# A change to a kernel

A Trainium2 kernel in Tile for eight cores. Each change is traced through the code before it is run; then its result is given, and at the end why.

## The inputs

From the reference program:

~~~python
D_MODEL = 1024
BATCH = 1
SEQ = 1024
DEPTH = 2
NSA_HEADS = 8
NSA_KV_GROUPS = 2
NSA_HPG = NSA_HEADS // NSA_KV_GROUPS
NSA_HEAD_DIM = 64
NSA_WIDTH = NSA_HEADS * NSA_HEAD_DIM
NSA_KV_WIDTH = NSA_KV_GROUPS * NSA_HEAD_DIM
NSA_N_KV = 6
CMP_BLOCK = 32
CMP_STRIDE = 16
SEL_BLOCK = 64
SEL_TOP_N = 16
WINDOW = 512
NSA_QBLOCK = 64
POOL_WINDOWS = (2, 4, 8, 16)
POOL_GROUPS = len(POOL_WINDOWS)
POOL_WIDTH = D_MODEL - NSA_WIDTH
POOL_GROUP_DIM = POOL_WIDTH // POOL_GROUPS
A_IN = NSA_WIDTH + NSA_N_KV * NSA_KV_WIDTH + 3 * NSA_HEADS + POOL_WIDTH
GLA_HEADS = 4
GLA_KEY_WIDTH = D_MODEL // 2
GLA_VAL_WIDTH = D_MODEL
GLA_DK = GLA_KEY_WIDTH // GLA_HEADS
GLA_DV = GLA_VAL_WIDTH // GLA_HEADS
GLA_GATE_RANK = 16
GLA_TAU = 16.0
GLA_CHUNK = 64
C_IN = 2 * GLA_KEY_WIDTH + 2 * GLA_VAL_WIDTH + GLA_GATE_RANK
D_FF = 4 * D_MODEL
N_EVEN = (DEPTH + 1) // 2
N_ODD = DEPTH // 2
ALPHA = (2 * DEPTH) ** 0.25
BETA = (8 * DEPTH) ** -0.25
LN_EPS = 1e-5
MASK_VALUE = -1e30
def setup_float32(seed: int = 0) -> dict:
    key = jax.random.key(0)
    ks = jax.random.split(key, 24)
    def nrm(k, shape, scale):
        return jax.random.normal(k, shape, jnp.float32) * scale
    DH = NSA_HEAD_DIM
    return {
        "x": nrm(ks[0], (BATCH, SEQ, D_MODEL), 1.0),
        "a_w_in": nrm(ks[1], (N_EVEN, D_MODEL, A_IN), D_MODEL ** -0.5),
        "a_cmp_pos": nrm(ks[2], (N_EVEN, 2, CMP_BLOCK, DH), 0.1),
        "a_cmp_w1": nrm(ks[3], (N_EVEN, 2, CMP_BLOCK * DH, DH), (CMP_BLOCK * DH) ** -0.5),
        "a_cmp_b1": nrm(ks[4], (N_EVEN, 2, DH), 0.02),
        "a_cmp_w2": nrm(ks[5], (N_EVEN, 2, DH, DH), DH ** -0.5),
        "a_pool_w": nrm(ks[6], (N_EVEN, POOL_GROUPS, POOL_GROUP_DIM, POOL_GROUP_DIM), POOL_GROUP_DIM ** -0.5),
        "a_pool_scale": 1.0 + nrm(ks[7], (N_EVEN, POOL_WIDTH), 0.1),
        "a_w_out": nrm(ks[8], (N_EVEN, D_MODEL, D_MODEL), BETA * D_MODEL ** -0.5),
        "c_w_in": nrm(ks[9], (N_ODD, D_MODEL, C_IN), D_MODEL ** -0.5),
        "c_gate_w2": nrm(ks[10], (N_ODD, GLA_GATE_RANK, GLA_KEY_WIDTH), GLA_GATE_RANK ** -0.5),
        "c_gate_b": nrm(ks[11], (N_ODD, GLA_KEY_WIDTH), 0.1),
        "c_norm_g": 1.0 + nrm(ks[12], (N_ODD, GLA_DV), 0.1),
        "c_w_out": nrm(ks[13], (N_ODD, D_MODEL, D_MODEL), BETA * D_MODEL ** -0.5),
        "ln1_g": 1.0 + nrm(ks[14], (DEPTH, D_MODEL), 0.05),
        "ln1_b": nrm(ks[15], (DEPTH, D_MODEL), 0.02),
        "ln2_g": 1.0 + nrm(ks[16], (DEPTH, D_MODEL), 0.05),
        "ln2_b": nrm(ks[17], (DEPTH, D_MODEL), 0.02),
        "mlp_w1": nrm(ks[18], (DEPTH, D_MODEL, D_FF), D_MODEL ** -0.5),
        "mlp_w2": nrm(ks[19], (DEPTH, D_FF, D_MODEL), BETA * D_FF ** -0.5),
    }
def setup_float32(seed=0):
    import zlib
    import numpy as np
    out = dict(_drawn_inputs(seed))
    spreads = {}
    factors = {'a_cmp_pos': 8.0, 'a_cmp_b1': 24.772, 'c_gate_b': 5.588, 'c_norm_g': 2.812}
    for name, (base, spread) in spreads.items():
        noise = np.random.default_rng([zlib.crc32(name.encode()), seed]).standard_normal(out[name].shape)
        drawn = base * np.exp(spread * noise) if base else spread * noise
        out[name] = __import__('jax').numpy.asarray(drawn.astype(out[name].dtype))
    for name, factor in factors.items():
        out[name] = (out[name] * factor).astype(out[name].dtype)
    return out
def setup_inputs():
    return {k: jnp.asarray(v).astype(jnp.bfloat16) for k, v in setup_float32(0).items()}
~~~

## The kernel

This version passes the check below.

~~~python
import numpy as np
import ml_dtypes
import concourse.bass as bass
from concourse import mybir
from concourse.libnrt import PhysicalAddress, get_dma_mask_from_physical, logical_to_physical_core_id
ACT = mybir.ActivationFunctionType
OP = mybir.AluOpType
AX = mybir.AxisListType
BF = mybir.dt.bfloat16
F32 = mybir.dt.float32
NEG = -1e30
ALPHA = 4.0 ** 0.25
EPS = 1e-5
NR2 = 5
POOLW = (2, 4, 8, 16)
G8 = [list(range(8))]
def input_shard_spec():
    return {
        "a_pool_w": (None, ("core_a", "core_b"), None, "hbm"),
        "a_pool_scale": (None, ("core_a", "core_b", "hbm")),
    }
def _consts():
    i = np.arange(128)
    eye = np.eye(128)
    cmask = np.where(i[None, :] <= i[:, None], 0.0, NEG)
    wmask = np.where(i[None, :] > i[:, None], 0.0, NEG)
    t = np.arange(1024)
    c = np.arange(128)
    ok = (16 * c[None, :] + 31 <= t[:, None]) & (c[None, :] < 63)
    cm = np.where(ok, 0.0, NEG)
    cmn = cm[:, :64].reshape(8, 128, 64).transpose(1, 0, 2).reshape(128, 512)
    big = np.concatenate([eye, cmask, cmask.T, wmask, wmask.T, cmn, cm.T], axis=1)
    bands = np.zeros((4, 128, 3, 128))
    for g, w in enumerate(POOLW):
        d = i[None, :] - i[:, None]
        bands[g, :, 0] = np.where((d + 128) < w, 1.0 / w, 0.0)
        inw = (d >= 0) & (d < w)
        bands[g, :, 1] = np.where(inw, 1.0 / w, 0.0) - eye
        bands[g, :, 2] = np.where(inw, 1.0 / np.minimum(i[None, :] + 1, w), 0.0) - eye
    bf = ml_dtypes.bfloat16
    same = (i[:, None] // 64) == (i[None, :] // 64)
    tri_b = np.where(same & (i[:, None] <= i[None, :]), -1.0 / 16, 0.0)
    tri_l = np.where(i[:, None] > i[None, :], -1.0 / 16, 0.0)
    caus = np.where(i[:, None] <= i[None, :], 1.0, 0.0)
    f = np.concatenate([tri_b, tri_l, caus], axis=1).astype(np.float32)
    return big.astype(bf), bands.reshape(512, 384).astype(bf), f
def kernel(tc, ins, outs):
    nc = tc.nc
    big_np, bands_np, f_np = _consts()
    big_d = nc.inline_tensor(big_np, name="cbig")
    bands_d = nc.inline_tensor(bands_np, name="cbands")
    f_d = nc.inline_tensor(f_np, name="cf32")
    pid = nc.sync.partition_id()
    V, S, T, P = nc.vector, nc.scalar, nc.tensor, nc.gpsimd
    x = ins["x"][0]
    awin = ins["a_w_in"][0]
    sync_dep = mybir.DependencyInfo(mybir.DependencyClass.Sync, mybir.DependencyReason.DATA)
    E = mybir.EngineType
    S.preload_act_table_set("natural_log_exp_and_others")
    with tc.sbuf_pool(name="ps_", bufs=1) as cst, \
            tc.sbuf_pool(name="act", bufs=1) as sb, \
            tc.sbuf_pool(name="ring", bufs=10) as ring, \
            tc.psum_pool(name="psb", bufs=4) as psb:
        psw_cm = tc.psum_pool(name="psw", bufs=2)
        psw = psw_cm.__enter__()
        def bank(dt=F32):
            if dt == BF:
                return psb.tile([128, 1024], BF, name="bank", tag="bank")
            return psb.tile([128, 512], F32, name="bank", tag="bank")
        def wide():
            return psw.tile([128, 1024], F32, name="wide", tag="wide")
        def exchange(dst, src, **kw):
            with tc.collective(replica_groups=G8, shared_outs=[dst], sems=1) as cc:
                (recv,) = cc.sems
                inc = cc.remote_dma_broadcast_einops(dst, src, remote_sem=recv, **kw)
                cc.wait_inc(recv, inc, acquire=[dst])
                return cc.last_trigger
        asb_cm = tc.sbuf_pool(name="asb", bufs=1)
        asb = asb_cm.__enter__()
        wr = awin.rearrange("(k p) c -> p k c", p=128)
        wkv = asb.tile([128, 8, 768], BF, name="wkv")
        wq = asb.tile([128, 8, 512], BF, name="wq")
        wgu = asb.tile([128, 8, 536], BF, name="wgu")
        msk = asb.tile([128, 2176], BF, name="msk")
        nc.sync.dma_start(out=wkv[:, :, 0:384], in_=wr[:, :, 512:896])
        nc.sync.dma_start(out=msk[:, 0:640], in_=big_d[:, 0:640])
        xown = cst.tile([128, 1024], BF, name="xown")
        nc.sync.dma_start(out=xown[:], in_=x[bass.ds(pid * 128, 128), :])
        nc.sync.dma_start(out=wkv[:, :, 384:768], in_=wr[:, :, 896:1280])
        nc.sync.dma_start(out=wq[:], in_=wr[:, :, 0:512])
        nc.sync.dma_start(out=wgu[:, :, 0:280], in_=wr[:, :, 1280:1560])
        nc.sync.dma_start(out=wgu[:, :, 280:536], in_=wr[:, :, 1560:1816])
        wb = asb.tile([128, 32, 128], BF, name="wb")
        P.memset(wb[0:64, :, 64:128], 0.0)
        P.memset(wb[64:128, :, 0:64], 0.0)
        for j in range(2):
            js = slice(j * 64, (j + 1) * 64)
            nc.sync.dma_start(out=wb[js, :, js], in_=ins["a_cmp_w1"][0, j].rearrange("(s d) o -> d s o", d=64))
        big = cst.tile([128, 128], BF, name="big")
        eye = big[:]
        cmask = msk[:, 128:256]
        cmaskT = msk[:, 256:384]
        wmask = msk[:, 384:512]
        wmaskT = msk[:, 512:640]
        cmn = msk[:, 640:1152].rearrange("p (i c) -> p i c", i=8)
        cmt = msk[:, 1152:2176]
        V.tensor_copy(big[:], msk[:, 0:128])
        vt = cst.tile([68, 128], BF, name="vt")
        V.memset(vt[:], 0.0)
        pos = asb.tile([32, 2, 64], BF, name="pos")
        nc.sync.dma_start(out=pos[:], in_=ins["a_cmp_pos"][0].rearrange("j s d -> s j d"))
        bsc = asb.tile([128, 2], BF, name="bsc")
        nc.sync.dma_start(out=bsc[:, 0:1], in_=ins["a_cmp_b1"][0].rearrange("j (o e) -> (j o) e", e=1))
        nc.sync.dma_start(out=bsc[64:128, 1:2], in_=ins["a_pool_scale"][0].rearrange("(o e) -> o e", e=1))
        cw2 = asb.tile([128, 128], BF, name="cw2")
        P.memset(cw2[:], 0.0)
        bands = asb.tile([128, 3, 128], BF, name="bands")
        pw = asb.tile([128, 128], BF, name="pw")
        P.memset(pw[:, 0:64], 0.0)
        fc = cst.tile([128, 384], F32, name="fc")
        cwa = cst.tile([128, 8, 16], BF, name="cwa")
        cwin = ins["c_w_in"][0].rearrange("(k p) c -> p k c", p=128)
        gw2 = cst.tile([128, 512], BF, name="gw2")
        P.memset(gw2[:], 0.0)
        def second_loads():
            res = [
                nc.sync.dma_start(out=bands[:].rearrange("p a b -> p (a b)"),
                                  in_=bands_d[bass.ds(pid // 2 * 128, 128), :]),
                nc.sync.dma_start(out=pw[:, 64:128], in_=ins["a_pool_w"][0, 0]),
            ]
            for j in range(2):
                js = slice(j * 64, (j + 1) * 64)
                res.append(nc.sync.dma_start(out=cw2[js, js], in_=ins["a_cmp_w2"][0, j]))
            res.append(nc.sync.dma_start(out=msk[:, 640:2176], in_=big_d[:, 640:2176]))
            for i in res:
                tc.add_manual_dep(i.ins, trig.ins.name, sync_dep, reason="exchange first")
        def late_loads():
            for n, nm in enumerate(("ln1_g", "ln1_b", "ln2_g", "ln2_b")):
                nc.sync.dma_start(out=vt[n * 16:(n + 1) * 16, :],
                                  in_=ins[nm][:, :].rearrange("i (k p) -> (i k) p", p=128))
            nc.sync.dma_start(out=vt[66:68, :],
                              in_=ins["c_norm_g"][:, :].rearrange("a (k p) -> (a k) p", p=128))
            nc.sync.dma_start(out=fc[:], in_=f_d[:, :])
            nc.sync.dma_start(out=cwa[:], in_=cwin[:, :, 3072:3088])
            nc.sync.dma_start(out=gw2[0:16, :], in_=ins["c_gate_w2"][0])
            nc.sync.dma_start(out=gw2[16:17, :], in_=ins["c_gate_b"][:, :])
        epst = cst.tile([128, 2], F32, name="epst")
        V.memset(epst[:, 0:1], EPS / ALPHA ** 2)
        V.memset(epst[:, 1:2], EPS)
        F = 776
        snd = asb.tile([128, 8, F], BF, name="snd")
        rcv = asb.tile([128, 8, F], BF, name="rcv")
        P.memset(snd[64:128, :, 0:256], 1.0)
        P.memset(snd[64:128, :, 384:512], 0.0)
        P.memset(snd[:, :, 576:577], 1.0)
        P.memset(snd[:, :, 641:642], 1.0)
        P.memset(snd[:, :, 773:776], 0.0)
        xoT = asb.tile([128, 8, 128], BF, name="xoT")
        for n in range(2):
            xps = bank(BF)
            for k in range(4):
                T.transpose(xps[:, k * 128:(k + 1) * 128], xown[:, n * 512 + k * 128:n * 512 + (k + 1) * 128], eye)
            (V.tensor_copy if n else S.copy)(xoT[:, n * 4:n * 4 + 4, :],
                                             xps[:, 0:512].rearrange("p (k t) -> p k t", k=4))
        def projT(w, cols):
            p = bank()
            for m, c0 in enumerate(cols):
                for k in range(8):
                    T.matmul(p[:, m * 128:(m + 1) * 128], w[:, k, c0:c0 + 128], xoT[:, k, :],
                             start=(k == 0), stop=(k == 7))
            return p
        def dup(eng, out, src, shape):
            src = src.unsqueeze(1).to_broadcast(shape)
            (eng.copy if eng is S else eng.tensor_copy)(out, src)
        for cols, places, eng in (((0, 128), ((0, 256), (64, 256)), S), ((256, 512), ((0, 0), (0, 128)), V)):
            kvp = projT(wkv, cols)
            for m, (lo, c0) in enumerate(places):
                for g in range(2):
                    dup(eng, snd[lo:lo + 64, g * 4:g * 4 + 4, c0:c0 + 128],
                        kvp[g * 64:(g + 1) * 64, m * 128:(m + 1) * 128], [64, 4, 128])
        vp = bank()
        for m, c0 in enumerate((384, 640)):
            for k in range(8):
                T.matmul(vp[:, m * 128:(m + 1) * 128], xoT[:, k, :], wkv[:, k, c0:c0 + 128],
                         start=(k == 0), stop=(k == 7))
        for m, c0 in enumerate((512, 577)):
            for g in range(2):
                dup(S, snd[:, g * 4:g * 4 + 4, c0:c0 + 64],
                    vp[:, m * 128 + g * 64:m * 128 + g * 64 + 64], [128, 4, 64])
        qp = projT(wq, (0, 128, 256, 384))
        q4 = qp[:].rearrange("p (m t) -> p m t", m=4)
        V.tensor_scalar(snd[0:64, 0:8:2, 384:512], q4[0:64], 0.125, None, op0=OP.mult)
        V.tensor_scalar(snd[0:64, 1:8:2, 384:512], q4[64:128], 0.125, None, op0=OP.mult)
        for n in range(2):
            upj = bank()
            c0, w = (0, 280) if n == 0 else (280, 256)
            for k in range(8):
                T.matmul(upj[:, 0:w], xoT[:, k, :], wgu[:, k, c0:c0 + w], start=(k == 0), stop=(k == 7))
            if n == 0:
                S.copy(snd[:, :, 770:773], upj[:, 0:24].rearrange("p (s e) -> p s e", s=8))
            u4 = upj[:, w - 256:w].rearrange("p (g c) -> p g c", g=2)
            (V.tensor_copy if n else S.copy)(
                snd[:, n * 4:n * 4 + 4, 642:770].rearrange("p (g e) c -> p g e c", g=2),
                u4.unsqueeze(2).to_broadcast([128, 2, 2, 128]))
        trig = exchange(rcv[:], snd[:], rearrange="R p S f -> S p R f")
        rd = []
        gate = [trig, 3]
        def rdma(dst, src):
            i = nc.sync.dma_start(out=dst, in_=src)
            n = len(rd)
            if gate[1] > 0:
                gate[1] -= 1
                tc.add_manual_dep(i.ins, gate[0].ins.name, sync_dep, reason="exchange first")
            if n >= 3:
                tc.add_manual_dep(i.ins, rd[n - 3].ins.name, sync_dep, reason="few loads in flight")
            rd.append(i)
        second_loads()
        pools = [ring] * 10
        taken = [0]
        def slot():
            p = pools[taken[0] % len(pools)]
            taken[0] += 1
            return p.tile([128, 4096], BF, name="rw", tag="rw")
        def rload(k, src):
            t = slot()
            v = t[:].rearrange("p (k c) -> p k c", k=k)
            for n in range(2):
                ks = slice(n * k // 2, (n + 1) * k // 2)
                rdma(v[:, ks], src[:, ks])
            return v
        aw = ins["a_w_out"][0]
        def load_wo():
            res = []
            for n in range(2):
                cs = slice(n * 512, (n + 1) * 512)
                v = slot()[:].rearrange("p (k c) -> p k c", k=8)
                rdma(v[0:64], aw[0:512, cs].rearrange("(r p) c -> p r c", p=64))
                rdma(v[64:128], aw[512:1024, cs].rearrange("(r p) c -> p r c", p=64))
                res.append(v)
            return res
        def load_mlp(l, cs):
            w1 = ins["mlp_w1"][l].rearrange("(k p) c -> p k c", p=128)
            w2 = ins["mlp_w2"][l].rearrange("(m k p) c -> m p k c", p=128, k=4)
            res = []
            for c in cs:
                a = rload(8, w1[:, :, c * 512:(c + 1) * 512])
                b = rload(4, w2[c])
                res.append((a, b))
            return res
        def load_cw(n):
            return rload(8, cwin[:, :, n * 512:(n + 1) * 512])
        wo = load_wo()
        mlp0 = load_mlp(0, range(1))
        late_loads()
        mlp0 += load_mlp(0, range(1, 2))
        posT = asb.tile([128, 32], BF, name="posT")
        bias1 = asb.tile([128, 1], F32, name="bias1")
        psc = asb.tile([128, 1], F32, name="psc")
        pps = bank(BF)
        T.transpose(pps[:, 0:32], pos[:].rearrange("s j d -> s (j d)"), eye[0:32, 0:32])
        V.tensor_copy(posT[:], pps[:, 0:32])
        cp2 = bank()
        for s in range(32):
            T.matmul(cp2[:, 0:1], wb[:, s, :], posT[:, s:s + 1], start=(s == 0), stop=(s == 31))
        V.tensor_tensor(bias1[:], cp2[:, 0:1], bsc[:, 0:1], op=OP.add)
        V.tensor_scalar(psc[64:128], bsc[64:128, 1:2], 1.0 / ALPHA, None, op0=OP.mult)
        vT = cst.tile([128, 68], F32, name="vT")
        vTa = cst.tile([128, 68], F32, name="vTa")
        def vectors():
            vps = bank(BF)
            T.transpose(vps[:, 0:68], vt[:], eye[0:68, 0:68])
            V.tensor_copy(vT[:], vps[:, 0:68])
            V.tensor_scalar(vTa[:], vT[:], 1.0 / ALPHA, None, op0=OP.mult)
        qd = asb.tile([128, 3, 8, 128], BF, name="qd")
        nm = asb.tile([128, 3, 8], F32, name="nm")
        def row_max(i):
            qz = rcv[:, i, 384:512]
            groups = [(0, 1)] if i < 4 else [(0,), (1,)]
            for bs in groups:
                sn = wide()
                for n, b in enumerate(bs):
                    j0 = 0 if b == 0 else max(0, i - 4)
                    nt = i - j0 + 1
                    for t0 in range(0, nt, 4):
                        t1 = min(nt, t0 + 4)
                        far = b == 1 and t0 == 0 and i >= 4
                        o = sn[:, n * 512 + t0 * 128:n * 512 + t1 * 128]
                        T.matmul(o, qz, rcv[:, j0 + t0:j0 + t1, b * 128:b * 128 + 128],
                                 start=True, stop=not (far or t1 == nt))
                        if far:
                            T.matmul(o[:, 0:128], eye, wmask, start=False, stop=True)
                        if t1 == nt:
                            T.matmul(o[:, (t1 - t0 - 1) * 128:(t1 - t0) * 128], eye, cmask, start=False, stop=True)
                if len(bs) == 2:
                    V.tensor_reduce(nm[:, 0:2, i], sn[:].rearrange("p (b c) -> p b c", b=2)[:, :, 0:nt * 128],
                                    axis=AX.X, op=OP.max, negate=True)
                else:
                    V.tensor_reduce(nm[:, bs[0], i:i + 1], sn[:, 0:nt * 128], axis=AX.X, op=OP.max, negate=True)
                yield
        def max_diag(g, engines):
            cs = slice(g * 2, g * 2 + 2)
            for h in range(2):
                hs = slice(h * 64, h * 64 + 64)
                engines[h].tensor_tensor(
                    qd[64:128, 0:2, cs, hs], eye[hs, hs].unsqueeze(1).unsqueeze(1).to_broadcast([64, 2, 2, 64]),
                    nm[hs, 0:2, cs].unsqueeze(3).to_broadcast([64, 2, 2, 64]), op=OP.mult)
        def max_cmp_diag():
            for h in range(2):
                hs = slice(h * 64, h * 64 + 64)
                (P if h else V).tensor_tensor(qd[64:128, 2, :, hs], eye[hs, hs].unsqueeze(1).to_broadcast([64, 8, 64]),
                                nm[hs, 2, :].unsqueeze(2).to_broadcast([64, 8, 64]), op=OP.mult)
        gates = asb.tile([128, 8, 3], F32, name="gates")
        gel = asb.tile([128, 128], BF, name="gel")
        P.memset(gel[:], 0.0)
        kC = asb.tile([128, 128], BF, name="kC")
        P.memset(kC[64:128, :], 1.0)
        vc = asb.tile([128, 65], BF, name="vc")
        P.memset(vc[:, 64:65], 1.0)
        h1 = asb.tile([128, 64], F32, name="h1")
        h2 = asb.tile([128, 64], F32, name="h2")
        def gate_values():
            P.tensor_scalar(gates[:], rcv[:, :, 770:773], -1.0, 40.0, op0=OP.mult, op1=OP.min)
            for func, kw in ((ACT.Exp, {}), (ACT.Ln, {"bias": 1.0}), (ACT.Exp, {"scale": -1.0})):
                S.activation(gates[:], gates[:], func, **kw)
        def compress():
            cp = bank()
            for s in range(32):
                cb_ = (s // 16) * 64
                T.matmul(cp[:, cb_:cb_ + 64], wb[:, s, :], rcv[:, :, 256 + s % 16:384:16], start=(s % 16 == 0),
                         stop=(s % 16 == 15))
            hv, h2v = h1[:, 0:63], h2[:, 0:63]
            V.tensor_scalar(hv, cp[:, 0:63], bias1[:], None, op0=OP.add)
            V.tensor_tensor(hv, hv, cp[:, 65:128], op=OP.add)
            P.tensor_tensor(h2v, hv, hv, op=OP.mult)
            P.tensor_scalar(h2v, h2v, 0.044715, 1.0, op0=OP.mult, op1=OP.add)
            P.tensor_tensor(h2v, h2v, hv, op=OP.mult)
            P.tensor_scalar(h2v, h2v, -2 * 0.7978845608028654, 40.0, op0=OP.mult, op1=OP.min)
            yield
            for func, kw in ((ACT.Exp, {}), (ACT.Ln, {"bias": 1.0}), (ACT.Exp, {"scale": -1.0})):
                S.activation(h2v, h2v, func, **kw)
            yield
            P.tensor_tensor(gel[:, 0:63], h2v, hv, op=OP.mult)
            yield
            kcp = bank()
            T.matmul(kcp[:, 0:128], cw2[:], gel[:], start=True, stop=True)
            S.copy(kC[0:64, :], kcp[0:64, 0:128])
            T.matmul(kcp[:, 128:192], gel[:], cw2[:, 64:128], start=True, stop=True)
            S.copy(vc[:, 0:64], kcp[:, 128:192])
            yield
        feat = asb.tile([128, 8, 128], BF, name="feat")
        featf = feat[:].rearrange("p s t -> p (s t)")
        rT = asb.tile([128, 1024], BF, name="rT")
        def pooled(n):
            p = bank()
            for tt in range(4):
                t = n * 4 + tt
                o = p[:, tt * 128:(tt + 1) * 128]
                if t > 0:
                    T.matmul(o, rcv[:, t - 1, 642:770], bands[:, 0, :], start=True, stop=False)
                T.matmul(o, rcv[:, t, 642:770], bands[:, 2 if t == 0 else 1, :], start=(t == 0), stop=True)
            S.copy(rT[:, n * 512:(n + 1) * 512], p[:])
        def pooled_out(n):
            py = bank()
            T.matmul(py[:], pw[:], rT[:, n * 512:(n + 1) * 512], start=True, stop=True)
            S.mul(featf[64:128, n * 512:(n + 1) * 512], py[64:128, :], psc[64:128])
        def cmp_max():
            sc = bank()
            for i in range(8):
                o = sc[:, i * 64:(i + 1) * 64]
                T.matmul(o, rcv[:, i, 384:512], kC[:, 0:64], start=True, stop=False)
                T.matmul(o, eye, cmn[:, i, :], start=False, stop=True)
            V.tensor_reduce(nm[:, 2, :], sc[:].rearrange("p (i c) -> p i c", i=8), axis=AX.X, op=OP.max, negate=True)
            V.tensor_scalar(nm[:, 2, :], nm[:, 2, :], 1e29, None, op0=OP.min)
            max_cmp_diag()
        ob = asb.tile([128, 8, 128], BF, name="ob")
        P.memset(ob[:, :, 64:128], 0.0)
        pts = {}
        def scores(g):
            i0, i1 = 2 * g, 2 * g + 1
            big_, small = [], []
            for j in range(0, i1 + 1):
                ii = [i for i in (i0, i1) if j <= i]
                (big_ if len(ii) == 2 else small).append((0, j, ii))
            for j in range(max(0, i0 - 4), i1 + 1):
                ii = [i for i in (i0, i1) if j <= i <= j + 4]
                (big_ if len(ii) == 2 else small).append((1, j, ii))
            todo = big_ + small
            while todo:
                unit, n = [], 0
                while todo and n + 128 * len(todo[0][2]) <= 512:
                    p = todo.pop(0)
                    unit.append((p, n))
                    n += 128 * len(p[2])
                st = bank()
                for (b, j, ii), o0 in unit:
                    o = st[:, o0:o0 + 128 * len(ii)]
                    qs = qd[:, b, ii[0]:ii[-1] + 1, :]
                    diag = ii[0] == j
                    far = b == 1 and ii[-1] == j + 4
                    T.matmul(o, rcv[:, j, b * 128:b * 128 + 128], qs, start=True, stop=not (diag or far))
                    if diag:
                        T.matmul(o[:, 0:128], eye, cmaskT, start=False, stop=True)
                    if far:
                        T.matmul(o[:, -128:], eye, wmaskT, start=False, stop=True)
                pt = asb.tile([128, 512], BF, name="pt", tag="pt", bufs=16)
                S.activation(pt[:, 0:n], st[:, 0:n], ACT.Exp)
                for (b, j, ii), o0 in unit:
                    for m, i in enumerate(ii):
                        pts[(b, j, i)] = pt[:, o0 + m * 128:o0 + m * 128 + 128]
                yield
        def cmp_scores():
            for c in range(2):
                st = bank()
                T.matmul(st[:], kC[:], qd[:, 2, c * 4:c * 4 + 4, :], start=True, stop=False)
                T.matmul(st[:], eye, cmt[:, c * 512:c * 512 + 512], start=False, stop=True)
                pt = asb.tile([128, 512], BF, name="ptc%d" % c)
                S.activation(pt[:], st[:], ACT.Exp)
                for m in range(4):
                    pts[(2, 0, c * 4 + m)] = pt[:, m * 128:(m + 1) * 128]
                yield
        def values(g):
            op_ = bank()
            o4 = op_[:, 0:390].rearrange("p (b i e) -> p b i e", b=3, i=2)
            for m in range(2):
                i = 2 * g + m
                T.matmul(o4[:, 0, m, :], pts[(2, 0, i)], vc[:], start=True, stop=True)
                for b in range(2):
                    js = list(range(0 if b == 0 else max(0, i - 4), i + 1))
                    v0 = 512 + 65 * b
                    for j in js:
                        T.matmul(o4[:, b + 1, m, :], pts[(b, j, i)], rcv[:, j, v0:v0 + 65],
                                 start=(j == js[0]), stop=(j == js[-1]))
            co = asb.tile([128, 3, 2], F32, name="co", bufs=2)
            V.tensor_scalar(co[:], o4[:, :, :, 64], 1e-30, None, op0=OP.max)
            V.reciprocal(co[:], co[:])
            V.tensor_tensor(co[:], co[:], gates[:, 2 * g:2 * g + 2, :].rearrange("p i e -> p e i"), op=OP.mult)
            tm = asb.tile([128, 3, 2, 64], F32, name="tm", bufs=2)
            V.tensor_tensor(tm[:], o4[:, :, :, 0:64], co[:].unsqueeze(3).to_broadcast([128, 3, 2, 64]), op=OP.mult)
            V.tensor_tensor(tm[:, 0], tm[:, 0], tm[:, 1], op=OP.add)
            V.tensor_tensor(ob[:, 2 * g:2 * g + 2, 0:64], tm[:, 0], tm[:, 2], op=OP.add)
        def flip(g):
            ops = bank(BF)
            for m in range(2):
                T.transpose(ops[:, m * 128:(m + 1) * 128], ob[:, 2 * g + m, :], eye)
            S.mul(featf[0:64, g * 256:g * 256 + 256], ops[0:64, 0:256], 1.0 / ALPHA)
        with tc.manual_schedule(engines={E.PE, E.Activation, E.DVE, E.Pool}):
            V.tensor_copy(qd[0:64, 0], rcv[0:64, :, 384:512])
            S.copy(qd[0:64, 1], rcv[0:64, :, 384:512])
            cmpr = compress()
            rm = {i: row_max(i) for i in range(8)}
            next(rm[7])
            next(cmpr)
            next(rm[7])
            pooled(0)
            pooled(1)
            next(rm[6])
            next(rm[6])
            pooled_out(0)
            pooled_out(1)
            S.copy(qd[0:64, 2], rcv[0:64, :, 384:512])
            next(cmpr)
            max_diag(3, (V, P))
            next(rm[5])
            next(rm[5])
            next(cmpr)
            sc = {g_: scores(g_) for g_ in range(4)}
            def take(g_, n=1):
                for _ in range(n):
                    next(sc[g_], None)
            take(3, 2)
            next(rm[4])
            next(cmpr)
            take(3)
            next(rm[4])
            max_diag(2, (V, P))
            take(3)
            cmp_max()
            take(3)
            next(rm[3])
            take(3, 3)
            next(rm[2])
            max_diag(1, (V, P))
            take(2, 2)
            next(rm[1])
            take(2)
            next(rm[0])
            max_diag(0, (V, P))
            gate_values()
            take(2, 9)
            for _ in cmp_scores():
                pass
            take(1, 2)
            values(3)
            take(1, 9)
            values(2)
            take(0, 9)
            flip(3)
            values(1)
            values(0)
            flip(2)
            flip(1)
            flip(0)
        vectors()
        fr = sb.tile([128, 8, 128], BF, name="fr")
        gate[:] = [exchange(fr[:], feat[:], rearrange="R p S t -> S p R t"), 3]
        mlp0 += load_mlp(0, range(2, 4))
        psw_cm.__exit__(None, None, None)
        psx_cm = tc.psum_pool(name="psx", bufs=4)
        psx = psx_cm.__enter__()
        def pair():
            return [psx.tile([128, 512], F32, name="half", tag="half") for _ in range(2)]
        def layer_norm_stats(y):
            st6 = sb.tile([128, 2, 6], F32, name="st6", bufs=2)
            for n in range(2):
                V.bn_stats(st6[:, n, :], y[n][:])
            mv = sb.tile([128, 2], F32, name="mv", bufs=2)
            V.bn_aggr(mv[:], st6[:].rearrange("p a b -> p (a b)"))
            rstd = sb.tile([128, 1], F32, name="rstd", bufs=2)
            S.activation(rstd[:], mv[:, 1:2], ACT.Ln, bias=epst[:, 0:1])
            S.activation(rstd[:], rstd[:], ACT.Exp, scale=-0.5)
            nmu = sb.tile([128, 1], F32, name="nmu", bufs=2)
            V.tensor_scalar(nmu[:], mv[:, 0:1], -1.0, None, op0=OP.mult)
            nmr = sb.tile([128, 1], F32, name="nmr", bufs=2)
            S.mul(nmr[:], nmu[:], rstd[:])
            return rstd, nmr, mv
        def norm_T(y, gcol, bcol, name):
            rstd, nmr, mv = layer_norm_stats(y)
            xh = [sb.tile([128, 512], BF, name="xh%d" % n, bufs=2) for n in range(2)]
            S.activation(xh[0][:], y[0][:], ACT.Identity, bias=nmr[:], scale=rstd[:])
            V.tensor_scalar(xh[1][:], y[1][:], mv[:, 0:1], rstd[:], op0=OP.subtract, op1=OP.mult)
            xn = sb.tile([128, 8, 128], BF, name="xn", bufs=2)
            for n in range(2):
                p = bank(BF)
                for k in range(4):
                    T.transpose(p[:, k * 128:(k + 1) * 128], xh[n][:, k * 128:(k + 1) * 128], eye)
                for kk in range(4):
                    k = n * 4 + kk
                    src = p[:, kk * 128:(kk + 1) * 128]
                    if n == 0:
                        S.activation(xn[:, k, :], src, ACT.Identity,
                                     bias=vT[:, bcol + k:bcol + k + 1], scale=vT[:, gcol + k:gcol + k + 1])
                    else:
                        V.tensor_scalar(xn[:, k, :], src, vT[:, gcol + k:gcol + k + 1],
                                        vT[:, bcol + k:bcol + k + 1], op0=OP.mult, op1=OP.add)
            return xn
        def res_T(y, xn):
            for k in range(8):
                T.matmul(y[k // 4][:, k % 4 * 128:k % 4 * 128 + 128], xn[:, k, :], eye, start=(k % 4 == 0), stop=False)
        def mlp(xn, w):
            y = pair()
            hs = {}
            def up(c):
                p = bank()
                if c == 0:
                    for n, k in enumerate((0, 4, 1, 5, 2, 6, 3, 7)):
                        for m in range(4):
                            T.matmul(p[:, m * 128:(m + 1) * 128], w[c][0][:, k, m * 128:(m + 1) * 128], xn[:, k, :],
                                     start=(n == 0 and m == 0), stop=(n == 7 and m == 3))
                else:
                    for m in range(4):
                        for k in range(8):
                            T.matmul(p[:, m * 128:(m + 1) * 128], w[c][0][:, k, m * 128:(m + 1) * 128], xn[:, k, :],
                                     start=(k == 0), stop=(k == 7))
                rl = sb.tile([128, 512], BF, name="rl", bufs=2)
                S.activation(rl[:], p[:], ACT.Relu, scale=ALPHA ** -0.5)
                h = sb.tile([128, 4, 128], BF, name="h", bufs=3)
                V.tensor_tensor(h[:].rearrange("p a b -> p (a b)"), rl[:], rl[:], op=OP.mult)
                hs[c] = h
            def down(c):
                for n in range(2):
                    for k in range(4):
                        T.matmul(y[n][:], hs[c][:, k, :], w[c][1][:, k, n * 512:(n + 1) * 512],
                                 start=False, stop=(c == 7 and k == 3))
            up(0)
            res_T(y, xn)
            for c in range(1, 8):
                up(c)
                down(c - 1)
            down(7)
            return y
        y = pair()
        for n in range(2):
            cs = slice(n * 512, (n + 1) * 512)
            T.matmul(y[n][:], eye, xown[:, cs], start=True, stop=False)
            for k in range(8):
                T.matmul(y[n][:], fr[:, k, :], wo[n][:, k, :], start=False, stop=(k == 7))
        asb_cm.__exit__(None, None, None)
        ring2_cm = tc.sbuf_pool(name="ring2", bufs=NR2)
        ring2 = ring2_cm.__enter__()
        pools = [ring2] * NR2 + [ring] * 10
        taken[0] = 0
        mlp0 += load_mlp(0, range(4, 8))
        ck = load_cw(1)
        cv = [load_cw(2), load_cw(3)]
        cq = load_cw(0)
        cr = [load_cw(4), load_cw(5)]
        cwo_src = ins["c_w_out"][0].rearrange("(k p) c -> p k c", p=128)
        cwo = [rload(8, cwo_src[:, :, n * 512:(n + 1) * 512]) for n in range(2)]
        mlp1 = []
        x1 = norm_T(y, 0, 16, "x1")
        y = mlp(x1, mlp0)
        x2 = norm_T(y, 32, 48, "x2")
        with tc.sbuf_pool(name="csb", bufs=1) as cb, \
                tc.manual_schedule(engines={E.PE, E.Activation, E.DVE, E.Pool}):
            def proj_N(w, out, ks=range(8)):
                for k in ks:
                    T.matmul(out, x2[:, k, :], w(k), start=(k == 0), stop=(k == 7))
            def proj_T(w, out):
                for h in range(4):
                    for k in range(8):
                        T.matmul(out[:, h * 128:(h + 1) * 128], w[:, k, h * 128:(h + 1) * 128], x2[:, k, :],
                                 start=(k == 0), stop=(k == 7))
            ap_ = bank()
            proj_N(lambda k: cwa[:, k, :], ap_[:, 0:16])
            an = cb.tile([128, 128], BF, name="an")
            P.memset(an[:], 0.0)
            P.memset(an[:, 16:17], 1.0)
            V.tensor_copy(an[:, 0:16], ap_[:, 0:16])
            kp = bank()
            proj_N(lambda k: ck[:, k, :], kp[:], range(4))
            atr = bank(BF)
            T.transpose(atr[:, 0:128], an[:], eye)
            aT = cb.tile([128, 128], BF, name="aT")
            V.tensor_copy(aT[:], atr[:, 0:128])
            proj_N(lambda k: ck[:, k, :], kp[:], range(4, 8))
            z = bank()
            T.matmul(z[:], aT[:], gw2[:], start=True, stop=True)
            za = cb.tile([128, 512], F32, name="za")
            S.activation(za[:], z[:], ACT.Abs)
            S.activation(za[:], za[:], ACT.Exp, scale=-1.0)
            S.activation(za[:], za[:], ACT.Ln, bias=1.0)
            zm = cb.tile([128, 512], F32, name="zm")
            V.tensor_scalar(zm[:], z[:], -1.0, 0.0, op0=OP.mult, op1=OP.max)
            V.tensor_tensor(zm[:], zm[:], za[:], op=OP.add)
            vps = pair()
            vb = [cb.tile([128, 512], BF, name="vb%d" % n) for n in range(2)]
            for n in range(2):
                proj_N(lambda k: cv[n][:, k, :], vps[n][:])
            e3p = bank()
            T.matmul(e3p[:], fc[:, 128:256], zm[:], start=True, stop=True)
            bp = bank()
            for h in range(4):
                T.matmul(bp[:, h * 128:(h + 1) * 128], zm[:, h * 128:(h + 1) * 128], fc[:, 0:128], start=True, stop=True)
            S.copy(vb[0][:], vps[0][:])
            V.tensor_copy(vb[1][:], vps[1][:])
            e3 = cb.tile([128, 512], F32, name="e3")
            S.activation(e3[:], e3p[:], ACT.Exp)
            khat = cb.tile([128, 512], BF, name="khat")
            V.tensor_tensor(khat[:], kp[:], e3[:], op=OP.mult)
            e1 = cb.tile([128, 4, 128], F32, name="e1")
            e2 = cb.tile([128, 4, 128], F32, name="e2")
            bp4 = bp[:].rearrange("p (h t) -> p h t", h=4)
            S.activation(e1[:], bp4, ACT.Exp)
            up_ = pair()
            for h in range(4):
                T.matmul(up_[h // 2][:, h % 2 * 256:h % 2 * 256 + 256], khat[:, h * 128:(h + 1) * 128],
                         vb[h // 2][:, h % 2 * 256:h % 2 * 256 + 256], start=True, stop=True)
            us = cb.tile([128, 8, 132], BF, name="us")
            P.memset(us[:, :, 130:132], 0.0)
            dd = cb.tile([128, 4], F32, name="dd")
            V.tensor_tensor(dd[:], e1[:, :, 63], e1[:, :, 127], op=OP.mult)
            dd2 = dd[:].unsqueeze(2).to_broadcast([128, 4, 2])
            ush = us[:].rearrange("p (h e) f -> p h e f", h=4)
            V.tensor_copy(ush[:, :, :, 128], dd2)
            V.tensor_tensor(ush[:, :, :, 129], dd2, ush[:, :, :, 128], op=OP.subtract)
            S.copy(us[:, 0:4, 0:128], up_[0][:].rearrange("p (s e) -> p s e", s=4))
            V.tensor_copy(us[:, 4:8, 0:128], up_[1][:].rearrange("p (s e) -> p s e", s=4))
            e1c = cb.tile([128, 4, 128], F32, name="e1c")
            e2c = cb.tile([128, 4, 128], F32, name="e2c")
            last = e1[:, :, 63:64].to_broadcast([128, 4, 64])
            ur = cb.tile([128, 8, 132], BF, name="ur")
            trg = exchange(ur[:], us[:], rearrange="R p S f -> S p R f")
            gate[:] = [trg, 3]
            mlp1 += load_mlp(1, range(1))
            S.activation(e2[:], bp4, ACT.Exp, scale=-1.0)
            P.tensor_tensor(e2c[:, :, 0:64], e2[:, :, 0:64], last, op=OP.mult)
            P.tensor_copy(e2c[:, :, 64:128], e2[:, :, 64:128])
            P.tensor_tensor(e1c[:, :, 64:128], e1[:, :, 64:128], last, op=OP.mult)
            P.tensor_copy(e1c[:, :, 0:64], e1[:, :, 0:64])
            qk = 128.0 ** -0.5
            rps = pair()
            proj_N(lambda k: cr[0][:, k, :], rps[0][:])
            ktp = bank()
            proj_T(ck, ktp)
            kk = cb.tile([128, 4, 192], BF, name="kk")
            kt4 = ktp[:].rearrange("p (h t) -> p h t", h=4)
            sr = [cb.tile([128, 512], F32, name="sr%d" % n) for n in range(2)]
            srb = [cb.tile([128, 512], BF, name="srb%d" % n) for n in range(2)]
            def gate_exp(n):
                V.tensor_scalar(sr[n][:], rps[n][:], -1.0, 40.0, op0=OP.mult, op1=OP.min)
                S.activation(sr[n][:], sr[n][:], ACT.Exp)
                S.activation(sr[n][:], sr[n][:], ACT.Ln, bias=1.0)
                S.activation(sr[n][:], sr[n][:], ACT.Exp, scale=-1.0)
            def gate_mul(n):
                V.tensor_tensor(srb[n][:], rps[n][:], sr[n][:], op=OP.mult)
            gate_exp(0)
            V.tensor_tensor(kk[:, :, 64:192], kt4, e2c[:], op=OP.mult)
            V.tensor_tensor(kk[:, :, 0:64], kt4[:, :, 0:64], e2[:, :, 0:64], op=OP.mult)
            qtp = bank()
            proj_T(cq, qtp)
            proj_N(lambda k: cr[1][:, k, :], rps[1][:])
            dr = cb.tile([128, 8], F32, name="dr")
            V.tensor_tensor(dr[:], ur[:, :, 128], ur[:, :, 129], op=OP.add)
            pf = cb.tile([128, 8, 128], BF, name="pf")
            P.memset(pf[:, 0, :], 0.0)
            S.copy(pf[:, 1, :], ur[:, 0, 0:128])
            run = ur[:, 0, 0:128]
            for r in range(1, 7):
                nxt = cb.tile([128, 128], F32, name="nxt", bufs=7) if r < 6 else pf[:, 7, :]
                V.scalar_tensor_tensor(nxt[:], run, dr[:, r:r + 1], ur[:, r, 0:128], op0=OP.mult, op1=OP.add)
                if r < 6:
                    S.copy(pf[:, r + 1, :], nxt[:])
                    run = nxt[:]
            st_ = cb.tile([128, 8, 128], BF, name="st_")
            trg = exchange(st_[:], pf[:], rearrange="R p S f -> S p R f")
            gate[:] = [trg, 3]
            mlp1 += load_mlp(1, range(1, 8))
            stf = st_[:].rearrange("p s f -> p (s f)")
            qq = cb.tile([128, 4, 192], BF, name="qq")
            qt4 = qtp[:].rearrange("p (h t) -> p h t", h=4)
            V.scalar_tensor_tensor(qq[:, :, 0:128], qt4, qk, e1c[:], op0=OP.mult, op1=OP.mult)
            V.scalar_tensor_tensor(qq[:, :, 128:192], qt4[:, :, 64:128], qk, e1[:, :, 64:128], op0=OP.mult, op1=OP.mult)
            atp = bank()
            at4 = atp[:].rearrange("p (h t) -> p h t", h=4)
            for h in range(4):
                T.matmul(at4[:, h, 0:64], kk[:, h, 0:128], qq[:, h, 0:64], start=True, stop=True)
                T.matmul(at4[:, h, 64:128], kk[:, h, 64:192], qq[:, h, 128:192], start=True, stop=True)
            att = cb.tile([128, 4, 128], BF, name="att")
            V.tensor_tensor(att[:], at4, fc[:, 256:384].unsqueeze(1).to_broadcast([128, 4, 128]), op=OP.mult)
            gate_exp(1)
            gate_mul(0)
            gate_mul(1)
            op_ = [bank(), bank()]
            for h in range(4):
                T.matmul(op_[h // 2][:, h % 2 * 256:h % 2 * 256 + 256], att[:, h, :],
                         vb[h // 2][:, h % 2 * 256:h % 2 * 256 + 256], start=(h % 2 == 0), stop=False)
            for h in range(4):
                T.matmul(op_[h // 2][:, h % 2 * 256:h % 2 * 256 + 256], qq[:, h, 0:128],
                         stf[:, h * 256:(h + 1) * 256], start=False, stop=(h % 2 == 1))
            ss = cb.tile([128, 4], F32, name="ss")
            sq = cb.tile([128, 256], F32, name="sq", bufs=2)
            on = [cb.tile([128, 512], BF, name="on%d" % n) for n in range(2)]
            for h in range(2):
                S.activation(sq[:], op_[0][:, h * 256:(h + 1) * 256], ACT.Square, accum_out=ss[:, h:h + 1])
            V.tensor_tensor(on[1][:], op_[1][:], srb[1][:], op=OP.mult)
            V.tensor_tensor(on[0][:], op_[0][:], srb[0][:], op=OP.mult)
            for h in range(2, 4):
                S.activation(sq[:], op_[1][:, h % 2 * 256:h % 2 * 256 + 256], ACT.Square, accum_out=ss[:, h:h + 1])
            rst = cb.tile([128, 4], F32, name="rst")
            S.activation(rst[:], ss[:], ACT.Ln, bias=epst[:, 1:2], scale=1.0 / 256)
            S.activation(rst[:], rst[:], ACT.Exp, scale=-0.5)
            dg = [cb.tile([128, 128], BF, name="dg%d" % h) for h in range(4)]
            for h in range(4):
                V.tensor_scalar(dg[h][:], eye, rst[:, h:h + 1], None, op0=OP.mult)
            y = pair()
            res_T(y, x2)
            onT = cb.tile([128, 8, 128], BF, name="onT")
            for n in range(2):
                p = bank()
                for k in range(4):
                    T.matmul(p[:, k * 128:(k + 1) * 128], on[n][:, k * 128:(k + 1) * 128], dg[n * 2 + k // 2][:],
                             start=True, stop=True)
                for e in range(2):
                    src = p[:].rearrange("p (k t) -> p k t", k=4)[:, e:4:2, :]
                    if n:
                        S.mul(onT[:, 4 + e:8:2, :], src, vTa[:, 66 + e:67 + e])
                    else:
                        V.tensor_scalar(onT[:, e:4:2, :], src, vTa[:, 66 + e:67 + e], None, op0=OP.mult)
            for n in range(2):
                for k in range(8):
                    T.matmul(y[n][:], onT[:, k, :], cwo[n][:, k, :], start=False, stop=(k == 7))
        x3 = norm_T(y, 8, 24, "x3")
        with tc.sbuf_pool(name="fsb", bufs=1) as fb:
            gB = fb.tile([128, 1024], BF, name="gB")
            bB = fb.tile([128, 1024], BF, name="bB")
            nc.scalar.dma_start(out=gB[:], in_=ins["ln2_g"][1:2, :].to_broadcast([128, 1024]))
            nc.scalar.dma_start(out=bB[:], in_=ins["ln2_b"][1:2, :].to_broadcast([128, 1024]))
            oa = [fb.tile([128, 8, 512], BF, name="oa%d" % n) for n in range(2)]
            for n in range(2):
                P.memset(oa[n][:], 0.0)
            y = mlp(x3, mlp1)
            st6 = fb.tile([128, 2, 6], F32, name="st6")
            for n in range(2):
                V.bn_stats(st6[:, n, :], y[n][:])
            mv = fb.tile([128, 2], F32, name="mv")
            V.bn_aggr(mv[:], st6[:].rearrange("p a b -> p (a b)"))
            rstd = fb.tile([128, 1], F32, name="rstd")
            S.activation(rstd[:], mv[:, 1:2], ACT.Ln, bias=epst[:, 0:1])
            S.activation(rstd[:], rstd[:], ACT.Exp, scale=-0.5)
            ow = [fb.tile([128, 512], BF, name="ow%d" % n) for n in range(2)]
            for n in range(2):
                cs = slice(n * 512, (n + 1) * 512)
                of = fb.tile([128, 512], F32, name="of%d" % n)
                V.scalar_tensor_tensor(of[:], y[n][:], mv[:, 0:1], gB[:, cs], op0=OP.subtract, op1=OP.mult)
                V.scalar_tensor_tensor(ow[n][:], of[:], rstd[:], bB[:, cs], op0=OP.mult, op1=OP.add)
            with tc.collective(replica_groups=G8, shared_outs=[oa[0][:], oa[1][:]], sems=2) as cc:
                for arm in tc.SwitchCoreId([E.Pool]):
                    rank = arm.logical % 8
                    dest = logical_to_physical_core_id(arm.logical - rank, arm.node_id_4, trn_type="TRN2")
                    mask = get_dma_mask_from_physical(int(arm) % 128, dest)
                    pnc = PhysicalAddress.from_phys(dest, node_id=arm.node_id_4).pnc
                    for n in range(2):
                        cc.remote_dma(oa[n][:, rank, :], ow[n][:], remote_sem=cc.sems[n], pid=pnc,
                                      routing_id=arm.pa.rid, dma_engine_mask=mask)
                    if rank == 0:
                        inc = 0
                        for r in range(8):
                            src = logical_to_physical_core_id(arm.logical + r, arm.node_id_4, trn_type="TRN2")
                            inc += bin(get_dma_mask_from_physical(src, dest)).count("1")
                        for n in range(2):
                            cc.wait_inc(cc.sems[n], inc, acquire=[oa[n][:]])
            outv = outs[0][0].rearrange("(r p) f -> p r f", p=128)
            for n in range(2):
                cs = slice(n * 512, (n + 1) * 512)
                for q in range(2):
                    (nc.sync if q else nc.scalar).dma_start(out=outv[:, 4 * q:4 * q + 4, cs], in_=oa[n][:, 4 * q:4 * q + 4, :])
        ring2_cm.__exit__(None, None, None)
        psx_cm.__exit__(None, None, None)
~~~

## The check

Each version is built for the chip and then run in the instruction-level simulator with its race detector on. The run must end, and the outputs must be finite and agree with the reference within bounds. A version can fail by a data race, a semaphore race, a deadlock, NaN or inf, wrong values, a read of memory that it has not written, or a refusal by the build. The simulator fills memory that was never written with NaN and refuses most reads of bytes that still belong to an earlier tile. Tile gives a tile its slot at its first write; tiles of one tag take their slots in the order in which the code first writes them, while other ready work may be reordered; a deadlock over slots is found when the kernel is built.

## Change 1, to the kernel above

~~~diff
--- before.py
+++ after.py
@@ -69,6 +69,10 @@
             return psb.tile([128, 512], F32, name="bank", tag="bank")
         def wide():
             return psw.tile([128, 1024], F32, name="wide", tag="wide")
+        def warm(n):
+            junk = bank()
+            for _ in range(n):
+                T.matmul(junk[:], eye, msk[:, 128:640], start=True, stop=True)
         def exchange(dst, src, **kw):
             with tc.collective(replica_groups=G8, shared_outs=[dst], sems=1) as cc:
                 (recv,) = cc.sems
@@ -320,8 +324,8 @@
         h2 = asb.tile([128, 64], F32, name="h2")
         def gate_values():
             P.tensor_scalar(gates[:], rcv[:, :, 770:773], -1.0, 40.0, op0=OP.mult, op1=OP.min)
-            for func, kw in ((ACT.Exp, {}), (ACT.Ln, {"bias": 1.0}), (ACT.Exp, {"scale": -1.0})):
-                S.activation(gates[:], gates[:], func, **kw)
+            S.activation(gates[:], gates[:], ACT.Exp)
+            P.tensor_scalar(gates[:], gates[:], 1.0, None, op0=OP.add)
         def compress():
             cp = bank()
             for s in range(32):
@@ -372,8 +376,10 @@
             V.tensor_reduce(nm[:, 2, :], sc[:].rearrange("p (i c) -> p i c", i=8), axis=AX.X, op=OP.max, negate=True)
             V.tensor_scalar(nm[:, 2, :], nm[:, 2, :], 1e29, None, op0=OP.min)
             max_cmp_diag()
-        ob = asb.tile([128, 8, 128], BF, name="ob")
-        P.memset(ob[:, :, 64:128], 0.0)
+        ob = [asb.tile([128, 3, 2, 128], BF, name="ob%d" % g_) for g_ in range(4)]
+        for g_ in range(4):
+            P.memset(ob[g_][:, :, :, 64:128], 0.0)
+        os_ = {}
         pts = {}
         def scores(g):
             i0, i1 = 2 * g, 2 * g + 1
@@ -430,54 +436,60 @@
                     for j in js:
                         T.matmul(o4[:, b + 1, m, :], pts[(b, j, i)], rcv[:, j, v0:v0 + 65],
                                  start=(j == js[0]), stop=(j == js[-1]))
-            co = asb.tile([128, 3, 2], F32, name="co", bufs=2)
-            V.tensor_scalar(co[:], o4[:, :, :, 64], 1e-30, None, op0=OP.max)
-            V.reciprocal(co[:], co[:])
-            V.tensor_tensor(co[:], co[:], gates[:, 2 * g:2 * g + 2, :].rearrange("p i e -> p e i"), op=OP.mult)
-            tm = asb.tile([128, 3, 2, 64], F32, name="tm", bufs=2)
-            V.tensor_tensor(tm[:], o4[:, :, :, 0:64], co[:].unsqueeze(3).to_broadcast([128, 3, 2, 64]), op=OP.mult)
-            V.tensor_tensor(tm[:, 0], tm[:, 0], tm[:, 1], op=OP.add)
-            V.tensor_tensor(ob[:, 2 * g:2 * g + 2, 0:64], tm[:, 0], tm[:, 2], op=OP.add)
+            os_[g] = o4
+        def normalize(*gs):
+            co = {}
+            for g in gs:
+                co[g] = asb.tile([128, 3, 2], F32, name="co", bufs=4)
+                V.scalar_tensor_tensor(co[g][:], os_[g][:, :, :, 64], 1e-30,
+                                       gates[:, 2 * g:2 * g + 2, :].rearrange("p i e -> p e i"), op0=OP.max, op1=OP.mult)
+            for g in gs:
+                V.reciprocal(co[g][:], co[g][:])
+            for g in gs:
+                V.tensor_tensor(ob[g][:, :, :, 0:64], os_[g][:, :, :, 0:64],
+                                co[g][:].unsqueeze(3).to_broadcast([128, 3, 2, 64]), op=OP.mult)
         def flip(g):
-            ops = bank(BF)
+            ops = bank()
             for m in range(2):
-                T.transpose(ops[:, m * 128:(m + 1) * 128], ob[:, 2 * g + m, :], eye)
+                for b in range(3):
+                    T.matmul(ops[:, m * 128:(m + 1) * 128], ob[g][:, b, m, :], eye, start=(b == 0), stop=(b == 2))
             S.mul(featf[0:64, g * 256:g * 256 + 256], ops[0:64, 0:256], 1.0 / ALPHA)
         with tc.manual_schedule(engines={E.PE, E.Activation, E.DVE, E.Pool}):
+            cmpr = compress()
+            rm = {i: row_max(i) for i in range(8)}
+            sc = {g_: scores(g_) for g_ in range(4)}
+            def take(g_, n=1):
+                for _ in range(n):
+                    next(sc[g_], None)
+            warm(9)
             V.tensor_copy(qd[0:64, 0], rcv[0:64, :, 384:512])
             S.copy(qd[0:64, 1], rcv[0:64, :, 384:512])
-            cmpr = compress()
-            rm = {i: row_max(i) for i in range(8)}
+            gate_values()
+            next(rm[7])
             next(rm[7])
             next(cmpr)
-            next(rm[7])
             pooled(0)
             pooled(1)
             next(rm[6])
             next(rm[6])
+            next(cmpr)
             pooled_out(0)
             pooled_out(1)
-            S.copy(qd[0:64, 2], rcv[0:64, :, 384:512])
-            next(cmpr)
             max_diag(3, (V, P))
             next(rm[5])
             next(rm[5])
             next(cmpr)
-            sc = {g_: scores(g_) for g_ in range(4)}
-            def take(g_, n=1):
-                for _ in range(n):
-                    next(sc[g_], None)
+            take(3, 2)
+            S.copy(qd[0:64, 2], rcv[0:64, :, 384:512])
+            next(rm[4])
             take(3, 2)
             next(rm[4])
-            next(cmpr)
-            take(3)
-            next(rm[4])
             max_diag(2, (V, P))
-            take(3)
+            take(3, 2)
             cmp_max()
             take(3)
             next(rm[3])
-            take(3, 3)
+            take(2, 2)
             next(rm[2])
             max_diag(1, (V, P))
             take(2, 2)
@@ -485,21 +497,24 @@
             take(2)
             next(rm[0])
             max_diag(0, (V, P))
-            gate_values()
             take(2, 9)
             for _ in cmp_scores():
                 pass
             take(1, 2)
             values(3)
             take(1, 9)
+            take(0, 1)
             values(2)
+            normalize(3, 2)
             take(0, 9)
+            values(1)
             flip(3)
-            values(1)
             values(0)
+            normalize(1, 0)
             flip(2)
             flip(1)
             flip(0)
+            warm(10)
         vectors()
         fr = sb.tile([128, 8, 128], BF, name="fr")
         gate[:] = [exchange(fr[:], feat[:], rearrange="R p S t -> S p R t"), 3]
~~~

### Trace

1. The hunks in order.
 - `warm(n)` is new: one `bank()` tile takes n matmuls of `eye` by `msk[:, 128:640]`, and nothing reads it.
 - `gate_values`: Ln and the second Exp go; a Pool add of 1.0 on `gates` [128,8,3] F32 comes in.
 - `ob`: one [128,8,128] tile becomes four [128,3,2,128] tiles, with columns 64:128 zeroed; a dict `os_` is added.
 - `values(g)` keeps its PSUM view in `os_[g]`; `normalize(*gs)` does the division later with `co` at bufs=4; `tm` goes.
 - `flip(g)`: BF transposes become three accumulating F32 matmuls per token tile.
 - First half of the schedule: `warm(9)`, an earlier `gate_values()`, moved `next(cmpr)`, `take` and `S.copy(qd[0:64, 2])` calls.
 - Tail: `take(0, 1)`, two `normalize` calls, `warm(10)`.

2. `warm`: `eye` is `big`, written by `V.tensor_copy(big[:], msk[:, 0:128])`. `msk[:, 128:640]` lies inside the first load, `msk[:, 0:640]`. The output is 512 F32 columns, one bank, each matmul with `start=True`. Both operands are BF in SBUF. The later load `msk[:, 640:2176]` touches other columns. The read closes. After `warm(10)` the `asb` pool is still open, since `asb_cm.__exit__` follows the second exchange.

3. Gates: Exp(min(-x, 40)) followed by +1 gives 1+e^-x, the reciprocal of the sigmoid. In `normalize`, co = max(l, 1e-30)·(1+e^-x), then `V.reciprocal` gives sigmoid/l. The largest gate factor is about 2.4e17, and the smallest product about 1e-30, whose reciprocal is about 1e30; both are finite in F32. Where the compressed sum is zero its numerator is zero too. The only reader of `gates` is `normalize`, so the changed meaning is consistent. Pool touches SBUF alone here.

4. `normalize` operands: `scalar_tensor_tensor` reads `os_[g][:, :, :, 64]` from PSUM and `gates` from SBUF. The multiply reads one PSUM tensor and SBUF `co`. The Trainium skill's PSUM page allows a VectorE instruction one PSUM tensor input, and each of these has one. `co` has four buffers and two live tiles per call.

5. `flip`: `ob[g][:, b, m, :]` is [128 tokens, 128]; against `eye` it yields its transpose, and b=0..2 sum the three branches. Columns 0:64 come from `normalize`, 64:128 from the memset. The m=0 group stops before the m=1 start clears the bank's bits, and m=1 accumulates only on its own columns. m=0 keeps its data, because the skill's PSUM page says the clear drops bits, not data. Correct.

6. SBUF total, in bytes per partition with 32-byte padding. Before the attention tiles, `asb` from `wkv` to `psc` is 70176. `qd` to `rT` add 11616, giving 81792; the new `ob` 6144, `pt` 16384, the two `ptc` 2048 and `co` 128 give 106496. `ring` is 81920, `cst` 5984, `sb` 15744. The sum is 210144 against about 212992 (208 KiB). It fits, by roughly 2.8 KiB.

7. PSUM slots: do the banks held in `os_` starve the four `bank` slots? After `values(3)` come the last two units of group 1 (it has four; two were taken), one unit of group 0, then `values(2)`, then `normalize(3, 2)`. That is four further first writes while the bank of `values(3)` stays live. With slots taken from a free pool, the score units release after their Exp, so `values(2)` finds a slot. A strict rotation would return to the held slot and block. Tile allocates from free slots, so no cycle follows. Then `values(1)`, the bank of `flip(3)` and `values(0)` precede `normalize(1, 0)`; at most two held banks remain plus short-lived ones.

8. `pt` slots: group 3 makes 7 units (2+2+2+1 taken), group 2 makes 6 (2+2+1, then the rest), group 1 two before `values(3)`. That is 15 of 16. `values(3)` frees seven before the next three. Group 3 being complete when it is read: 2+2+2+1 = 7, so every `pts[(b, j, 6..7)]` exists. Closed.

9. `qd` order: `max_diag(3)` follows `rm[7]` and `rm[6]`; `max_diag(2)` follows `rm[5]` and both steps of `rm[4]`; `take(2, 2)` comes after `max_diag(2)`. `qd[0:64, 2]` is written before `cmp_scores`. Every `row_max` piece is advanced: two each for 7..4, one each for 3..0.

10. The generator `compress` has four `yield`s. Piece 1 ends after the Pool `op1=OP.min`, piece 2 after the three activations, piece 3 after `P.tensor_tensor(gel[:, 0:63], ...)`, and piece 4 holds `T.matmul(kcp[:, 0:128], cw2[:], gel[:], ...)`, `S.copy(kC[0:64, :], ...)` and `S.copy(vc[:, 0:64], ...)`. How often is it advanced now? Call 1 follows the second `next(rm[7])`. Call 2 follows the second `next(rm[6])`. Call 3 follows the second `next(rm[5])`. The former fourth call, between the two `next(rm[4])`, is a removed line, `-            next(cmpr)`. The added lines of that stretch are `take(3, 2)`, `S.copy(qd[0:64, 2], ...)` and `next(rm[4])`; none advances it.

11. Can another line run piece 4? The body of `compress` is outside the altered lines, so the yields stand as counted. No loop drains `cmpr`; `for _ in cmp_scores()` drains another generator. The old version made four calls, the new one three. Piece 4 is therefore never emitted.

12. Consequence: `kC` has a single writer, `P.memset(kC[64:128, :], 1.0)`; `vc` has only `P.memset(vc[:, 64:65], 1.0)`. `cmp_max` issues `T.matmul(o, rcv[:, i, 384:512], kC[:, 0:64], ...)` over all 128 partitions, so partitions 0..63 of `kC` are read with no writer. The zeros in `snd[64:128, :, 384:512]` cover only the upper query rows and do not mask the lower 64. `cmp_scores` reads the same rows and `values` reads `vc[:]`, 64 columns of which are unwritten. `asb` opens with no earlier pool released, so these bytes hold the NaN fill.

13. Ranking: the missing fourth step of `compress` is certain on every schedule and is first met at the `cmp_max` matmul. The slot pressure of step 7 is only a possibility, under an allocation other than the free pool. The forecast is a read of never-written `kC` bytes.

Verdict before the run: it reads memory that it has not written, or goes out of bounds (chance of passing: 2 in 100).

### Result

The version read memory that it had not written, or went out of bounds.

~~~text
concourse.bass_interp.WorkerFailure: Worker process crashed during simulation: 1 (exit code 1), 2 (exit code 1), 3 (exit code 1), 4 (exit code 1), 5 (exit code 1), 6 (exit code 1), 7 (exit code 1), 8 (exit code 1)
Worker 1 raised RuntimeError: Attempt to read data for sbuf tensor kC_377 (id: 41) accessed memory that's partially uninitialized
(The other workers' errors are in this exception's `raised`, and on stderr.)
~~~

## Trying a fix

Steps 10 to 12 of the trace found this fault. The message's `kC_377`, partially uninitialized, is the tile whose rows 0:64 lose their only writer with the fourth `next(cmpr)`, while rows 64:128 have the memset. The call must return before `cmp_max()`; it also supplies `vc[:, 0:64]`.

~~~diff
--- before.py
+++ after.py
@@ -483,4 +483,5 @@
             S.copy(qd[0:64, 2], rcv[0:64, :, 384:512])
             next(rm[4])
+            next(cmpr)
             take(3, 2)
             next(rm[4])
~~~

The fourth piece is emitted after `gel` is complete and before `cmp_max`, so `kC` and `vc` are whole at every read. It adds no SBUF tile and one short-lived `bank`, at a point where no value bank is held. The generator has exactly four yields, so the call cannot run past its end. The remaining risk is a fault in the late `normalize` and `flip` code, which the first failure hid; their operands and bank counts close. Chance of passing: 90 in 100.

The patched version passed the check.

The pass confirms that the fourth call closes the fault, and that the late `normalize` and `flip` lines hold in the simulator; the patched version was not run on a chip. The patch cures the fault: the last piece of `compress` is computed again. It takes back one deleted line, again right after the first `next(rm[4])`, where the old order went on with `take(3)` and the new one goes on with its second `take(3, 2)`, and keeps the rest. A call just before `cmp_max()` would also supply `kC`.

## Why change 1 failed

The deciding rule is Python's: a generator emits the code behind a `yield` only when it is advanced again, and leaving it unfinished raises no error. Before the change, four calls matched the four `yield`s. A chip would be harmed: the instructions that fill `kC[0:64]` and `vc[:, 0:64]` are absent from the program, so the compressed branch would use whatever SBUF held (not run).

The trace in hindsight. Steps 10 to 12 decided it: four `yield`s against three calls.

Step 8's count holds. Group 2 has 9 entries of 256 columns and 3 of 128, which `scores` packs into 6 units of at most 512 columns. Group 3 has 11 and 3, which make 7 units. With the two units of group 1 that is 15 of 16.

The pass of the patched version settles the doubts on slots and space in steps 6 and 7 for the simulator: the added call creates no SBUF tile, and its one `bank` tile is done with before `values(3)`. Step 7's "Tile allocates from free slots" agrees with the scheduler's free pool.

To carry over. When a change moves or deletes `next()` calls that emit a kernel piecewise, count the calls against the generator's `yield`s, and check that every piece, the last one included, is still emitted before its tiles are read.
